# A change to a kernel

A Trainium2 kernel in Tile. Each change is traced through the code before it is run; then its result is given, and at the end why.

## The inputs

From the reference program:

~~~python
D_MODEL = 1024
BATCH = 1
SEQ = 256
DEPTH = 1
CHUNK = 64
MEM_LEN = 256
Q_BLOCK = 128
EPS = 1e-6
RET_HEADS = 4
RET_DK = D_MODEL // RET_HEADS
RET_DV = 2 * RET_DK
RET_THETA_BASE = 10000.0
DIFF_HEADS = 8
DIFF_DK = D_MODEL // (2 * DIFF_HEADS)
DIFF_DV = 2 * DIFF_DK
ROPE_THETA = 500000.0
ROT_DIM = DIFF_DK // 4
LAMBDA_INIT_SCALE = 0.1
MEM_HEADS = 4
MEM_DH = D_MODEL // MEM_HEADS
D_FF = 2816
N_BRANCHES = 3
RET_QK_W = RET_HEADS * RET_DK
RET_V_W = RET_HEADS * RET_DV
DIFF_QK_W = DIFF_HEADS * 2 * DIFF_DK
DIFF_V_W = DIFF_HEADS * DIFF_DV
MEM_Q_W = MEM_HEADS * MEM_DH
GATE_W = N_BRANCHES * D_MODEL
IN_SPLITS = (RET_QK_W, RET_QK_W, RET_V_W, RET_V_W, DIFF_QK_W, DIFF_QK_W, DIFF_V_W, MEM_Q_W, GATE_W)
D_IN = int(sum(IN_SPLITS))
IN_OFFSETS = tuple(int(o) for o in np.cumsum(IN_SPLITS)[:-1])
kernel_name = "hybrid_retention_diffattn_memory_macaron"
~~~

The reference program's inputs, by name, type and shape:

~~~text
x: float32 [1, 256, 1024]
mem: float32 [1, 256, 1024]
positions: int32 [1, 256]
ffn1_norm: float32 [1, 1024]
ffn1_w_gate: float32 [1, 1024, 2816]
ffn1_w_up: float32 [1, 1024, 2816]
ffn1_w_down: float32 [1, 2816, 1024]
mix_norm: float32 [1, 1024]
w_in: float32 [1, 1024, 13312]
b_gate: float32 [1, 3072]
ret_w_o: float32 [1, 2048, 1024]
diff_q_norm: float32 [1, 64]
diff_k_norm: float32 [1, 64]
diff_lambda_q1: float32 [1, 64]
diff_lambda_k1: float32 [1, 64]
diff_lambda_q2: float32 [1, 64]
diff_lambda_k2: float32 [1, 64]
diff_subln: float32 [1, 128]
diff_w_o: float32 [1, 1024, 1024]
mem_norm: float32 [1, 1024]
mem_w_kv: float32 [1, 1024, 2048]
mem_q_norm: float32 [1, 256]
mem_k_norm: float32 [1, 256]
mem_w_o: float32 [1, 1024, 1024]
w_out: float32 [1, 1024, 1024]
ffn2_norm: float32 [1, 1024]
ffn2_w_gate: float32 [1, 1024, 2816]
ffn2_w_up: float32 [1, 1024, 2816]
ffn2_w_down: float32 [1, 2816, 1024]
final_norm: float32 [1, 1024]
~~~

## The kernel

This version passes the check below.

~~~python
import math
from contextlib import ExitStack, nullcontext
import numpy as np
import concourse.bass as bass
import concourse.tile as tile
from concourse import mybir
from concourse.masks import make_identity
from concourse._compat import with_exitstack
F32 = mybir.dt.float32
F32R = mybir.dt.float32r
I32 = mybir.dt.int32
AF = mybir.ActivationFunctionType
ALU = mybir.AluOpType
AX = mybir.AxisListType.X
PSUM = bass.MemoryType.PSUM
P = 128
D = 1024
S = 256
NT = S // P
KT = D // P
FF = 2816
NPAIR = FF // 256
EPS = 1e-6
RH, RDK, RDV = 4, 256, 512
DH, DDK, DDV = 8, 64, 128
MH, MDH = 4, 256
ROT = 16
CHUNK = 64
LAM_INIT = 0.8 - 0.6 * math.exp(-0.0)
O_RQ, O_RK, O_RV, O_RG = 0, 1024, 2048, 4096
O_DQ, O_DK, O_DV, O_MQ, O_G = 6144, 7168, 8192, 9216, 10240
NEG = -1e30
LEAD = S + 1 + 512
WARM = 10
MAGIC = 12582912.0
TWO_PI = 2.0 * math.pi
def _pieces():
    out, rest = [], TWO_PI
    for step in (2.0 ** -8, 2.0 ** -19, 2.0 ** -30):
        c = math.floor(rest / step) * step
        out.append(c)
        rest -= c
    out.append(rest)
    return out
C1, C2, C3, C4 = _pieces()
@with_exitstack
def layer_kernel(ctx, tc, a):
    nc = tc.nc
    V, A, G, T = nc.vector, nc.scalar, nc.gpsimd, nc.tensor
    keep = tc.keep_in_program_order
    cp = ctx.enter_context(tc.tile_pool(name="cp", bufs=1))
    gp = ctx.enter_context(tc.tile_pool(name="gp", bufs=12))
    wp = ctx.enter_context(tc.tile_pool(name="wp", bufs=3))
    tp = ctx.enter_context(tc.tile_pool(name="tp", bufs=14))
    sp = ctx.enter_context(tc.tile_pool(name="sp", bufs=24))
    pp = ctx.enter_context(tc.tile_pool(name="pp", bufs=4, space=PSUM))
    cnt = [0]
    def nm(s):
        cnt[0] += 1
        return f"{s}_{cnt[0]}"
    def big(shape, dt=F32, n="g"):
        return gp.tile([P] + shape, dt, tag="g", name=nm(n))
    def mid(shape, dt=F32, n="t"):
        return tp.tile([P] + shape, dt, tag="t", name=nm(n))
    def small(n, nme="s"):
        return sp.tile([P, n], F32, tag="s", name=nm(nme))
    def const(shape, n, dt=F32):
        return cp.tile([P] + shape, dt, tag=n, name=n)
    def psj(shape):
        return pp.tile([P] + shape, F32, tag="pj", name=nm("pj"))
    def psa(shape):
        return pp.tile([P] + shape, F32, tag="at", name=nm("at"))
    lanes = []
    def tick():
        for lane in list(lanes):
            if next(lane, None) is None:
                lanes.remove(lane)
    def start(*gens):
        def chain():
            for g in gens:
                for _ in g:
                    yield 1
        lanes.append(chain())
    def finish():
        while lanes:
            tick()
    def wchunk(w, k0, kt, n0, n, deint=False, parts=1):
        shape = [kt, n]
        raw = wp.tile([P] + shape, F32, tag="raw", name=nm("raw"))
        hi = wp.tile([P] + shape, F32R, tag="hi", name=nm("hi"))
        lo = wp.tile([P] + shape, F32R, tag="lo", name=nm("lo"))
        src = w[k0 * P:(k0 + kt) * P, n0:n0 + n].rearrange("(k p) n -> p k n", p=P)
        step = kt // parts
        for q in range(parts):
            c = slice(q * step, (q + 1) * step)
            nc.sync.dma_start(raw[:, c, :], src[:, c, :])
        for q in range(parts):
            c = slice(q * step, (q + 1) * step)
            rv, hv, lv = raw[:, c, :], hi[:, c, :], lo[:, c, :]
            hb = hv.bitcast(F32)
            if deint:
                rv = rv.rearrange("p k (i e) -> p k e i", e=2)
                hv, lv, hb = (v.rearrange("p k (e i) -> p k e i", e=2) for v in (hv, lv, hb))
            A.copy(hv, rv)
            h = step // 2
            for e in (slice(0, h), slice(h, step)):
                V.tensor_sub(lv[:, e], rv[:, e], hb[:, e])
        return hi, lo
    class Pair:
        def __init__(self, n):
            self.t = [big([KT // 2, 2, S], F32R, n) for _ in range(2)]
        def both(self, k):
            return self.t[k // 4][:, k % 4, :, :]
        def part(self, i, k0, k1):
            return self.t[k0 // 4][:, k0 % 4:(k1 - 1) % 4 + 1, i, :]
        def hi(self, k0, k1):
            return self.part(0, k0, k1)
        def lo(self, k0, k1):
            return self.part(1, k0, k1)
        def h(self, k):
            return self.t[k // 4][:, k % 4, 0, :]
        def l(self, k):
            return self.t[k // 4][:, k % 4, 1, :]
    def mm_s(ps, w, xT, ks=(0, KT), first=True, last=True, turns=True):
        hi, lo = w
        k0, k1 = ks
        def upper(nt):
            for k in range(k0, k1):
                T.matmul(ps[nt], hi[:, k, nt * P:(nt + 1) * P], xT.both(k), start=(first and k == k0), stop=False,
                         skip_group_check=True)
        def lower(nt):
            for k in range(k0, k1):
                T.matmul(ps[nt][:, 0, :], lo[:, k, nt * P:(nt + 1) * P], xT.h(k), start=False,
                         stop=(last and k == k1 - 1), skip_group_check=True)
        for f, nt in ((upper, 0), (lower, 0), (upper, 1), (lower, 1)) if turns else (
                (upper, 0), (upper, 1), (lower, 0), (lower, 1)):
            f(nt)
    def joined(ps):
        o = mid([2, S], F32, "jo")
        for nt in range(2):
            A.copy(o[:, nt, :], ps[nt][:, 1, :])
            V.tensor_add(o[:, nt, :], ps[nt][:, 0, :], o[:, nt, :])
        return o
    def mm_b(ps, w, xT, t, k0, kt, first, last, c0=0, n=512):
        hi, lo = w
        tk = slice(t * P, (t + 1) * P)
        c = slice(c0, c0 + n)
        for k in range(kt):
            T.matmul(ps, xT.h(k0 + k)[:, tk], hi[:, k, c], start=(first and k == 0), stop=False)
            T.matmul(ps, xT.l(k0 + k)[:, tk], hi[:, k, c], start=False, stop=False)
        for k in range(kt):
            T.matmul(ps, xT.h(k0 + k)[:, tk], lo[:, k, c], start=False, stop=(last and k == kt - 1))
    def mm3(o, terms):
        n = 3 * len(terms)
        i = 0
        for ah, al, bh, bl in terms:
            for l, r in ((ah, bh), (ah, bl), (al, bh)):
                T.matmul(o, l, r, start=(i == 0), stop=(i == n - 1))
                i += 1
    def proj_b(w, n0, xT):
        ps = [psj([512]) for _ in range(NT)]
        for half in range(2):
            wc = wchunk(w, half * 4, 4, n0, 512)
            for t in range(NT):
                mm_b(ps[t], wc, xT, t, half * 4, 4, half == 0, half == 1)
            if half == 0:
                tick()
        return ps
    def proj_s(w, n0, xT, deint=False, alloc=None):
        ps = [(alloc or psj)([2, S]) for _ in range(2)]
        wc = wchunk(w, 0, KT, n0, 256, deint)
        mm_s(ps, wc, xT, turns=alloc is not None)
        return joined(ps)
    st = {}
    expo = const([8], "expo")
    def pow_rstd(ms, n, out=None):
        r = small(n, "rstd") if out is None else out
        G.tensor_tensor(r, ms, expo[:, :n], ALU.pow)
        return r
    def rstd_of(ss, n, count, out=None):
        ms = small(n, "ms")
        V.tensor_scalar(ms, ss, 1.0 / count, EPS, ALU.mult, ALU.add)
        return pow_rstd(ms, n, out)
    def rows_to_free(r, alloc):
        dg = mid([NT, P], F32, "dg")
        ps = alloc([S])
        for t in range(NT):
            st["dg"] = V.tensor_scalar_mul(dg[:, t, :], ident, r[:, t:t + 1]).ins
            keep(T.matmul(ps[:, t * P:(t + 1) * P], ones, dg[:, t, :], start=True, stop=True))
        rb = mid([S], F32, "rb")
        V.tensor_copy(rb, ps)
        return rb
    def split_gain(src, col, hi, lo):
        i = A.activation(hi, src, AF.Copy, scale=col)
        return i, V.scalar_tensor_tensor(lo, src, col, hi.bitcast(F32), ALU.mult, ALU.subtract)
    NCOL = a["cols"].shape[1]
    vcol = const([NCOL], "vcol")
    A.preload_act_table(AF.Silu)
    G_MQ, G_MK, G_SUB, G_DQ, G_MIX, G_MEM, G_F2 = 0, 2, 4, 5, 7, 15, 23
    def col(i):
        return vcol[:, i:i + 1]
    ident = const([P], "ident")
    ones = const([P], "ones")
    def transpose(out, in_):
        T.transpose(out, in_, ident)
    lead = [big([2, LEAD], F32, "lead") for _ in range(KT // 2)]
    lsrc = a["lead"].rearrange("p (k c) -> p k c", c=LEAD)
    cut = S + 1 + 256
    nc.sync.dma_start(lead[0][:, 0, 0:cut], lsrc[:, 0, 0:cut])
    nc.sync.dma_start(lead[0].rearrange("p k c -> p (k c)")[:, cut:], a["lead"][:, cut:2 * LEAD])
    for k in (2, 3):
        nc.sync.dma_start(lead[1][:, k - 2, :], lsrc[:, k, :])
    for q in (2, 3):
        nc.sync.dma_start(lead[q], lsrc[:, 2 * q:2 * q + 2, :])
    V.memset(ones, 1.0)
    V.memset(expo, -0.5)
    warm = psa([P])
    for i in range(WARM):
        T.matmul(warm, ones, ones, start=True, stop=True)
    make_identity(nc, ident)
    def split_rows(xr, g0):
        p = Pair("xp")
        for k in range(KT):
            split_gain(xr[:, k, :], col(g0 + k), p.h(k), p.l(k))
        return p
    class Hidden:
        def __init__(self, hi, lo):
            self.hi, self.lo = hi, lo
        def h(self, k):
            return self.hi[:, k, :]
        def l(self, k):
            return self.lo[:, k, :]
    def ffn(xT, w, rb, hooks, first, alloc, end=None):
        wg, wu, wd = w
        acc = []
        state = {}
        def hidden(sg, av):
            rv = state["rb"].unsqueeze(1).broadcast_to([P, 2, S])
            V.tensor_mul(sg, sg, rv)
            A.activation(sg, sg, AF.Silu)
            V.tensor_mul(av, av, sg)
            ah = mid([2, S], F32R, "ah")
            al = mid([2, S], F32R, "al")
            A.copy(ah, av)
            V.tensor_sub(al, av, ah.bitcast(F32))
            return Hidden(ah, al)
        def gate_up(j, alloc=None):
            return proj_s(wg, j * 256, xT, alloc=alloc), proj_s(wu, j * 256, xT, alloc=alloc)
        raw = [first, gate_up(1, alloc)]
        state["rb"] = rb()
        ready = [hidden(*p) for p in raw]
        for j in range(NPAIR):
            aT = ready.pop(0)
            if j in hooks:
                hooks[j]()
            if j == 0:
                with tc.issue_after(st["dg"]):
                    ready.append(hidden(*gate_up(j + 2)))
            elif j + 2 < NPAIR:
                ready.append(hidden(*gate_up(j + 2)))
            wc = wchunk(wd, 2 * j, 2, 0, D)
            if j == 0:
                acc = [[psa([512]) for _ in range(2)] for _ in range(NT)]
            if end and j == NPAIR - 2:
                held = wc, aT
                continue
            if end and j == NPAIR - 1:
                for t, c0, n in end:
                    ps = acc[t][c0 // 512][:, 0:n] if c0 % 512 == 0 else psj([n])
                    fresh = c0 % 512 != 0
                    mm_b(ps, *held, t, 0, 2, fresh, False, c0, n)
                    mm_b(ps, wc, aT, t, 0, 2, False, True, c0, n)
                acc.append(ps)
                continue
            for t in range(NT):
                for hf in range(2):
                    mm_b(acc[t][hf], wc, aT, t, 0, 2, j == 0, j == NPAIR - 1, hf * 512)
        return acc
    def resid(x, acc, t, hf, scale=0.5):
        c = slice(hf * 512, (hf + 1) * 512)
        return V.scalar_tensor_tensor(x[:, t, c], acc[t][hf], scale, x[:, t, c], ALU.mult, ALU.add)
    rows = const([288], "rows")
    gqk = const([2], "gqk")
    nlam = const([1], "nlam")
    cosT = const([2, S], "cosT")
    sinT = const([2, S], "sinT")
    dtab = const([NT, 2, 2, ROT], "dtab")
    rinv = const([1], "rinv")
    dinv = const([8], "dinv")
    dgain = rows[:, 0:32].rearrange("p (i d) -> p i d", d=ROT)
    lamr = rows[:, 32:288].rearrange("p (i d) -> p i d", d=DDK)
    def vcols():
        keep(G.dma_start(vcol, a["cols"]))
        keep(V.tensor_scalar_mul(col(G_SUB), col(G_SUB), 1.0 - LAM_INIT))
        keep(V.memset(vcol[0:ROT, G_DQ:G_DQ + 2], 1.0))
        keep(V.memset(vcol[64:64 + ROT, G_DQ:G_DQ + 2], 1.0))
        keep(V.tensor_mul(gqk, vcol[:, G_MQ:G_MQ + 2], vcol[:, G_MK:G_MK + 2]))
    def sincos(ang, n, cos_out, sin_out):
        n0 = mid([n], F32, "n0")
        n1 = mid([n], F32, "n1")
        n2 = mid([n], F32, "n2")
        def turns():
            V.tensor_scalar(n0, ang, 1.0 / TWO_PI, MAGIC, ALU.mult, ALU.add)
            V.tensor_scalar_sub(n0, n0, MAGIC)
        def take(*terms):
            for m, c in terms:
                V.scalar_tensor_tensor(ang, m, -c, ang, ALU.mult, ALU.add)
        turns()
        V.tensor_scalar_add(n2, n0, MAGIC * 2.0 ** 20)
        V.tensor_scalar_sub(n2, n2, MAGIC * 2.0 ** 20)
        V.tensor_sub(n0, n0, n2)
        V.tensor_scalar_add(n1, n0, MAGIC * 2.0 ** 12)
        V.tensor_scalar_sub(n1, n1, MAGIC * 2.0 ** 12)
        take((n2, C1), (n2, C2), (n1, C1), (n1, C2), (n2, C3))
        turns()
        take((n0, C1), (n0, C2), (n1, C3), (n2, C4), (n0, C3), (n1, C4), (n0, C4))
        turns()
        take((n0, C1), (n0, C2), (n0, C3 + C4))
        lim = 3.1415925
        V.tensor_scalar(ang, ang, lim, -lim, ALU.min, ALU.max)
        A.activation(sin_out, ang, AF.Sin)
        V.tensor_scalar_mul(n0, ang, -1.0)
        V.tensor_max(ang, ang, n0)
        V.tensor_scalar(ang, ang, -1.0, math.pi / 2, ALU.mult, ALU.add)
        A.activation(cos_out, ang, AF.Sin)
    def tables_ret():
        pi = mid([S], I32, "pi")
        keep(G.dma_start(pi, a["positions"].partition_broadcast(P)))
        keep(G.dma_start(rinv, a["c_rinv"]))
        keep(G.dma_start(dinv, a["c_dinv"].partition_broadcast(P)))
        keep(G.dma_start(rows[:, 0:288], a["rows"].partition_broadcast(P)))
        ang = mid([S], F32, "ang")
        V.tensor_copy(ang, pi)
        V.tensor_scalar_mul(ang, ang, rinv)
        sincos(ang, S, cosT[:, 0, :], sinT[:, 0, :])
        V.tensor_copy(cosT[:, 1, :], cosT[:, 0, :])
        V.tensor_scalar_mul(sinT[:, 1, :], sinT[:, 0, :], -1.0)
    def tables_diff():
        pc = small(2, "pc")
        pci = const([2], "pci", I32)
        keep(G.dma_start(pci, a["positions"].rearrange("(t p) -> p t", p=P)))
        V.tensor_copy(pc, pci)
        ang2 = small(16, "ang2")
        for t in range(NT):
            V.tensor_scalar_mul(ang2[:, t * 8:(t + 1) * 8], dinv, pc[:, t:t + 1])
        cs = small(16, "cs")
        sn = small(16, "sn")
        sincos(ang2, 16, cs, sn)
        for t in range(NT):
            for i in range(2):
                c8 = cs[:, t * 8:(t + 1) * 8]
                s8 = sn[:, t * 8:(t + 1) * 8]
                V.tensor_mul(dtab[:, t, i, 0, 0:8], c8, dgain[:, i, 0:8])
                V.tensor_mul(dtab[:, t, i, 0, 8:16], c8, dgain[:, i, 8:16])
                V.scalar_tensor_tensor(dtab[:, t, i, 1, 0:8], s8, -1.0, dgain[:, i, 8:16], ALU.mult, ALU.mult)
                V.tensor_mul(dtab[:, t, i, 1, 8:16], s8, dgain[:, i, 0:8])
    def lam():
        pr = mid([2, DDK], F32, "pr")
        V.tensor_mul(pr, lamr[:, 0:4:2, :], lamr[:, 1:4:2, :])
        sm = small(2, "sm")
        V.reduce_sum(sm, pr, axis=AX)
        A.activation(sm, sm, AF.Exp)
        V.tensor_sub(nlam, sm[:, 1:2], sm[:, 0:1])
        V.tensor_scalar_add(nlam, nlam, -LAM_INIT)
    x = big([NT, D], F32, "x")
    def first_ffn1():
        pg, pu = ([psa([2, S]) for _ in range(2)] for _ in range(2))
        xT = Pair("xp")
        w = [[wp.tile([P, KT // 2, 512], F32R, tag=n, name=nm(n)) for n in ("hi", "lo")] for _ in range(2)]
        def split_w(k, c):
            hi, lo = (v[:, k % 4, c] for v in w[k // 4])
            raw = lead[k // 2][:, k % 2, S + 1:][:, c]
            keep(A.copy(hi, raw))
            keep(V.tensor_sub(lo, raw, hi.bitcast(F32)))
        def mm(ps, k, c0):
            hi, lo = (v[:, k % 4, c0:c0 + 256] for v in w[k // 4])
            for nt in range(2):
                T.matmul(ps[nt], hi[:, nt * P:(nt + 1) * P], xT.both(k), start=(k == 0), stop=False,
                         skip_group_check=True)
            for nt in range(2):
                T.matmul(ps[nt][:, 0, :], lo[:, nt * P:(nt + 1) * P], xT.h(k), start=False, stop=(k == KT - 1),
                         skip_group_check=True)
        for k in range(KT):
            blk = lead[k // 2][:, k % 2, :]
            for i in split_gain(blk[:, 0:S], blk[:, S:S + 1], xT.h(k), xT.l(k)):
                keep(i)
            for c in ((slice(0, 256), slice(256, 512)) if k == 0 else (slice(0, 512),)):
                split_w(k, c)
            mm(pg, k, 0)
            mm(pu, k, 256)
        st["xT"] = xT
        return joined(pg), joined(pu)
    def stats1():
        xv = a["x"].rearrange("(t p) d -> p t d", p=P)
        for t in range(NT):
            nc.sync.dma_start(x[:, t, :], xv[:, t, :])
        return token_rstd(psa, "half1")
    def token_rstd(alloc, name, behind=None):
        ss = small(NT, "ss")
        j = big([NT, D], F32, "sq")
        with tc.issue_after(behind) if behind else nullcontext():
            for t in range(NT):
                A.activation(j[:, t, :], x[:, t, :], AF.Square, accum_out=ss[:, t:t + 1])
        r = rstd_of(ss, NT, D)
        rb = rows_to_free(r, alloc)
        st[name] = const([NT], name)
        V.tensor_scalar_mul(st[name], r, 0.5)
        return rb
    def mem_load():
        mt = big([KT, S], F32, "memT")
        nc.sync.dma_start(mt, a["memT"].rearrange("(k p) t -> p k t", p=P))
        m = big([NT, D], F32, "mem")
        nc.sync.dma_start(m, a["mem"].rearrange("(t p) d -> p t d", p=P))
        st["mem"], st["mt"] = m, mt
    def mem_norm():
        m = st["mem"]
        ss = small(NT, "ss")
        for t in range(NT):
            A.activation(m[:, t, :], m[:, t, :], AF.Square, accum_out=ss[:, t:t + 1])
        memr = const([NT], "memr")
        rstd_of(ss, NT, D, out=memr)
        memr2 = const([NT], "memr2")
        V.tensor_mul(memr2, memr, memr)
        st["memr"], st["memr2"] = memr, memr2
        st["memT"] = split_rows(st["mt"], G_MEM)
    hooks = {1: vcols, 2: tables_ret, 3: tables_diff, 5: mem_load, 7: mem_norm}
    w1s = (a["ffn1_w_gate"], a["ffn1_w_up"], a["ffn1_w_down"])
    pgu = first_ffn1()
    acc = ffn(st["xT"], w1s, stats1, hooks, pgu, psj)
    hT = Pair("hp")
    def mix_norm():
        xs = big([NT, D], F32, "xs")
        for t in range(NT):
            for hf in range(2):
                resid(x, acc, t, hf, st["half1"][:, t:t + 1])
            ss = small(1, "ss")
            A.activation(xs[:, t, :], x[:, t, :], AF.Square, accum_out=ss)
            r = rstd_of(ss, 1, D)
            V.tensor_scalar_mul(xs[:, t, :], x[:, t, :], r)
        lam()
        yield 1
        yield 1
        for q in range(4):
            ps = psa([2, S])
            for k in range(2):
                for t in range(NT):
                    transpose(ps[:, k, t * P:(t + 1) * P], xs[:, t, (2 * q + k) * P:(2 * q + k + 1) * P])
            for k in range(2):
                kk = 2 * q + k
                split_gain(ps[:, k, :], col(G_MIX + kk), hT.h(kk), hT.l(kk))
            if q == 1:
                yield 1
    start(mix_norm())
    tick()
    memT = st["memT"]
    w_in = a["w_in"]
    w_kv = a["mem_w_kv"]
    def group_stats(ps, ss, n, width):
        for i in range(n):
            j = mid([width], F32, "junk")
            A.activation(j, ps[:, i * width:(i + 1) * width], AF.Square, accum_out=ss[:, i:i + 1])
    mk = big([NT, D], F32, "mk")
    mkh = big([MH, 2, S], F32R, "mkh")
    mkl = big([MH, 2, S], F32R, "mkl")
    def mem_kT():
        yield 1
        yield 1
        for h in range(MH):
            ps = psa([2, S])
            for d in range(2):
                for t in range(NT):
                    transpose(ps[:, d, t * P:(t + 1) * P], mk[:, t, h * MDH + d * P:h * MDH + (d + 1) * P])
            for d in range(2):
                split_gain(ps[:, d, :], gqk[:, d:d + 1], mkh[:, h, d, :], mkl[:, h, d, :])
            yield 1
    for b in range(2):
        ps = proj_b(w_kv, b * 512, memT)
        for t in range(NT):
            ss = small(2, "ss")
            group_stats(ps[t], ss, 2, MDH)
            V.tensor_scalar_mul(ss, ss, st["memr2"][:, t:t + 1])
            r = rstd_of(ss, 2, MDH)
            V.tensor_scalar_mul(r, r, st["memr"][:, t:t + 1])
            for i in range(2):
                c = slice(b * 512 + i * MDH, b * 512 + (i + 1) * MDH)
                V.tensor_scalar_mul(mk[:, t, c], ps[t][:, i * MDH:(i + 1) * MDH], r[:, i:i + 1])
        tick()
    start(mem_kT())
    mvh = big([NT, D], F32R, "mvh")
    mvl = big([NT, D], F32R, "mvl")
    for b in range(2):
        ps = proj_b(w_kv, D + b * 512, memT)
        for t in range(NT):
            c = slice(b * 512, (b + 1) * 512)
            split_gain(ps[t], st["memr"][:, t:t + 1], mvh[:, t, c], mvl[:, t, c])
        tick()
    def diff_nat(off, which):
        nat = big([NT, D], F32, "dn")
        for b in range(2):
            ps = proj_b(w_in, off + b * 512, hT)
            for t in range(NT):
                sq = mid([512], F32, "sq")
                A.activation(sq, ps[t], AF.Square)
                ss = small(8, "ss")
                V.reduce_sum(ss, sq.rearrange("p (g d) -> p g d", d=DDK), axis=AX)
                r = rstd_of(ss, 8, DDK)
                V.tensor_mul(
                    nat[:, t, b * 512:(b + 1) * 512].rearrange("p (g d) -> p g d", d=DDK),
                    ps[t].rearrange("p (g d) -> p g d", d=DDK),
                    r.unsqueeze(2).broadcast_to([P, 8, DDK]),
                )
            tick()
        return nat
    def diff_T(nat, which, oT):
        for t in range(NT):
            v = nat[:, t, :].rearrange("p (g d) -> p g d", d=DDK)
            t1 = mid([16, ROT], F32, "r1")
            t2 = mid([16, ROT], F32, "r2")
            ca = dtab[:, t, which, 0, :].unsqueeze(1).broadcast_to([P, 16, ROT])
            sa = dtab[:, t, which, 1, 0:8].unsqueeze(1).broadcast_to([P, 16, 8])
            sb = dtab[:, t, which, 1, 8:16].unsqueeze(1).broadcast_to([P, 16, 8])
            V.tensor_mul(t1, v[:, :, 0:ROT], ca)
            V.tensor_mul(t2[:, :, 0:8], v[:, :, 8:16], sa)
            V.tensor_mul(t2[:, :, 8:16], v[:, :, 0:8], sb)
            V.tensor_add(v[:, :, 0:ROT], t1, t2)
        yield 1
        yield 1
        for h2 in range(DH // 2):
            ps = psa([2, S])
            for i in range(2):
                for t in range(NT):
                    transpose(ps[:, i, t * P:(t + 1) * P], nat[:, t, (2 * h2 + i) * P:(2 * h2 + i + 1) * P])
            V.tensor_scalar_mul(oT[:, 2 * h2:2 * h2 + 2, :], ps, col(G_DQ + which))
            if h2 == 1:
                yield 1
    dqn = diff_nat(O_DQ, 0)
    dqT = big([DH, S], F32, "dqT")
    start(diff_T(dqn, 0, dqT))
    dkn = diff_nat(O_DK, 1)
    dkT = big([DH, S], F32, "dkT")
    start(diff_T(dkn, 1, dkT))
    mqn = {}
    mss = const([NT * MH], "mss")
    mrq = const([NT * MH], "mrq")
    for b in range(2):
        ps = proj_b(w_in, O_MQ + b * 512, hT)
        for t in range(NT):
            group_stats(ps[t], mss[:, t * MH + 2 * b:t * MH + 2 * b + 2], 2, MDH)
            mqn[b, t] = mid([512], F32, "mq")
            V.tensor_copy(mqn[b, t], ps[t])
        tick()
    mo = Pair("mo")
    def mem_head(h):
        ps = psa([2, S])
        for d in range(2):
            for t in range(NT):
                c = (h % 2) * MDH + d * P
                transpose(ps[:, d, t * P:(t + 1) * P], mqn[h // 2, t][:, c:c + P])
        qh = mid([2, S], F32R, "qh")
        ql = mid([2, S], F32R, "ql")
        A.copy(qh, ps)
        V.tensor_sub(ql, ps, qh.bitcast(F32))
        yield 1
        ps = psa([NT, S])
        for t in range(NT):
            c = slice(t * P, (t + 1) * P)
            mm3(ps[:, t, :], [(qh[:, d, c], ql[:, d, c], mkh[:, h, d, :], mkl[:, h, d, :]) for d in range(2)])
        mx = small(2, "mx")
        V.reduce_max(mx, ps, axis=AX)
        nb = small(2, "nb")
        sums = small(2, "sums")
        e = mid([NT, S], F32, "e")
        for t in range(NT):
            sc = mrq[:, t * MH + h:t * MH + h + 1]
            V.scalar_tensor_tensor(nb[:, t:t + 1], mx[:, t:t + 1], -1.0, sc, ALU.mult, ALU.mult)
            A.activation(e[:, t, :], ps[:, t, :], AF.Exp, bias=nb[:, t:t + 1], scale=sc,
                         accum_out=sums[:, t:t + 1])
        rs = small(2, "rs")
        V.reciprocal(rs, sums)
        for t in range(NT):
            V.tensor_scalar_mul(e[:, t, :], e[:, t, :], rs[:, t:t + 1])
        yield 1
        pt = psa([2, S])
        for m in range(2):
            for t in range(NT):
                transpose(pt[:, m, t * P:(t + 1) * P], e[:, t, m * P:(m + 1) * P])
        eh = mid([2, S], F32R, "eh")
        el = mid([2, S], F32R, "el")
        A.copy(eh, pt)
        V.tensor_sub(el, pt, eh.bitcast(F32))
        yield 1
        po = psa([2, S])
        for d in range(2):
            c = slice(h * MDH + d * P, h * MDH + (d + 1) * P)
            mm3(po[:, d, :], [(mvh[:, m, c], mvl[:, m, c], eh[:, m, :], el[:, m, :]) for m in range(2)])
        hs = mo.hi(2 * h, 2 * h + 2)
        A.copy(hs, po)
        V.tensor_sub(mo.lo(2 * h, 2 * h + 2), po, hs.bitcast(F32))
    rstd_of(mss, NT * MH, MDH, out=mrq)
    V.tensor_scalar_mul(mrq, mrq, 1.0 / math.sqrt(MDH))
    def wait(n):
        for _ in range(n):
            yield 1
    for h in range(MH):
        start(wait(h), mem_head(h))
    dv = big([NT, D], F32, "dv")
    for b in range(2):
        ps = proj_b(w_in, O_DV + b * 512, hT)
        for t in range(NT):
            A.copy(dv[:, t, b * 512:(b + 1) * 512], ps[t])
        tick()
    do = Pair("do")
    def diff_pair(hp):
        heads = (2 * hp, 2 * hp + 1)
        sums = small(8, "sums")
        es = []
        s2 = [[psa([3, P]) for _ in range(2)] for _ in heads]
        def score(i, r, t):
            pr, h = slice(r * 64, (r + 1) * 64), heads[i]
            keep(T.matmul(s2[i][r][:, t:2 * t + 1, :], dqT[pr, h, t * P:(t + 1) * P], dkT[pr, h, 0:(t + 1) * P],
                          start=True, stop=True))
        score(0, 1, 0)
        with tc.high_priority():
            score(0, 0, 0)
            for i, t in ((1, 0), (0, 1), (1, 1)):
                for r in (1, 0):
                    score(i, r, t)
        for i, h in enumerate(heads):
            e, s = [], s2[i]
            mx = small(6, "mx")
            for r in range(2):
                V.memset(s[r][0:64, 0:3:2, 64:128], NEG)
                V.reduce_max(mx[:, 3 * r:3 * r + 3], s[r], axis=AX)
            V.tensor_max(mx[:, 1:6:3], mx[:, 1:6:3], mx[:, 2:6:3])
            V.tensor_scalar_mul(mx, mx, -0.125)
            for r in range(2):
                w = mid([3, P], F32, "e")
                A.activation(w[:, 0, :], s[r][:, 0, :], AF.Exp, bias=mx[:, 3 * r:3 * r + 1], scale=0.125,
                             accum_out=sums[:, 2 * i + r:2 * i + r + 1])
                A.activation(w[:, 1:3, :], s[r][:, 1:3, :], AF.Exp, bias=mx[:, 3 * r + 1:3 * r + 2], scale=0.125,
                             accum_out=sums[:, 4 + 2 * i + r:5 + 2 * i + r])
                e.append(w)
            es.append(e)
        yield 1
        yield 1
        rs = small(8, "rs")
        V.reciprocal(rs, sums)
        cf = small(4, "cf")
        V.tensor_mul(cf, rs[:, 1:8:2], sums[:, 0:8:2])
        V.tensor_scalar_mul(cf, cf, nlam)
        for i in range(2):
            e, w = es[i]
            V.scalar_tensor_tensor(e[:, 0, :], w[:, 0, :], cf[:, i:i + 1], e[:, 0, :], ALU.mult, ALU.add)
            V.scalar_tensor_tensor(e[:, 1:3, :], w[:, 1:3, :], cf[:, 2 + i:3 + i], e[:, 1:3, :],
                                   ALU.mult, ALU.add)
        yield 1
        yield 1
        aT = []
        for i in range(2):
            e = es[i][0]
            pt = psa([3, P])
            for c in range(3):
                transpose(pt[:, c, :], e[:, c, :])
            at = mid([3, P], F32, "aT")
            A.copy(at, pt)
            aT.append(at)
        yield 1
        po = psa([2, 2, P])
        for i, h in enumerate(heads):
            c = slice(h * DDV, (h + 1) * DDV)
            T.matmul(po[:, 0, i, :], aT[i][:, 0, :], dv[:, 0, c], start=True, stop=True)
            T.matmul(po[:, 1, i, :], aT[i][:, 1, :], dv[:, 0, c], start=True, stop=False)
            T.matmul(po[:, 1, i, :], aT[i][:, 2, :], dv[:, 1, c], start=False, stop=True)
        pf = po.rearrange("p t i d -> p (t i) d")
        sq = mid([4, P], F32, "sq")
        A.activation(sq, pf, AF.Square)
        ss = small(4, "ss")
        V.reduce_sum(ss, sq, axis=AX)
        r0 = rs[:, 0:8:2]
        V.tensor_mul(ss, ss, r0)
        V.tensor_mul(ss, ss, r0)
        r = rstd_of(ss, 4, DDV)
        V.tensor_mul(r, r, r0)
        dn = mid([4, P], F32, "dn")
        V.tensor_mul(dn, pf, r.unsqueeze(2).broadcast_to([P, 4, P]))
        yield 1
        yield 1
        pt = psa([2, S])
        for i in range(2):
            for t in range(NT):
                transpose(pt[:, i, t * P:(t + 1) * P], dn[:, t * 2 + i, :])
        split_gain(pt, col(G_SUB), do.hi(2 * hp, 2 * hp + 2), do.lo(2 * hp, 2 * hp + 2))
    def gates(b):
        g = big([NT, D], F32, "tg")
        for n in range(2):
            c = slice(n * 512, (n + 1) * 512)
            bias = mid([512], F32, "bg")
            G.dma_start(bias, a["b_gate"][b * D + n * 512:b * D + (n + 1) * 512].partition_broadcast(P))
            ps = proj_b(w_in, O_G + b * D + n * 512, hT)
            for t in range(NT):
                V.tensor_add(g[:, t, c], ps[t], bias)
                A.activation(g[:, t, c], g[:, t, c], AF.Tanh, scale=0.5)
            tick()
        return g
    def merge(g, n, ps, m):
        c = slice(n * 512, (n + 1) * 512)
        for t in range(NT):
            gs = g[:, t, c]
            V.scalar_tensor_tensor(gs, gs, 1.0, ps[t], ALU.add, ALU.mult)
            if m is not None:
                V.tensor_add(m[:, t, c], m[:, t, c], gs)
    def branch(g, w, oT, m):
        for n in range(2):
            merge(g, n, proj_b(w, n * 512, oT), m)
            tick()
    start(wait(0), diff_pair(0), diff_pair(2))
    start(wait(5), diff_pair(1), diff_pair(3))
    m = gates(2)
    branch(m, a["mem_w_o"], mo, None)
    ro = [Pair("ro") for _ in range(2)]
    def ret_rope(o):
        t2 = mid([2, S], F32, "rt")
        V.tensor_mul(t2, o, sinT)
        V.tensor_mul(o, o, cosT)
        V.tensor_add(o[:, 0, :], o[:, 0, :], t2[:, 1, :])
        V.tensor_add(o[:, 1, :], o[:, 1, :], t2[:, 0, :])
        return o
    def ret_proj(h):
        dm = mid([3, P], F32, "dm")
        nc.sync.dma_start(dm, a["c_decay"][h].rearrange("p (c q) -> p c q", q=P))
        qT = ret_rope(proj_s(w_in, O_RQ + h * RDK, hT, True))
        tick()
        kT = ret_rope(proj_s(w_in, O_RK + h * RDK, hT, True))
        tick()
        pv = proj_b(w_in, O_RV + h * RDV, hT)
        rv = big([2, NT, RDV], F32R, "rv")
        for t in range(NT):
            A.copy(rv[:, 0, t, :], pv[t])
            V.tensor_sub(rv[:, 1, t, :], pv[t], rv[:, 0, t, :].bitcast(F32))
        tick()
        pg = proj_b(w_in, O_RG + h * RDV, hT)
        sg = []
        for t in range(NT):
            s = mid([RDV], F32, "sg")
            A.activation(s, pg[t], AF.Tanh, scale=0.5)
            V.scalar_tensor_tensor(s, s, 1.0, pg[t], ALU.add, ALU.mult)
            sg.append(s)
        tick()
        start(ret_attn(h, qT, kT, rv, sg, dm))
    def ret_attn(h, qT, kT, rv, sg, dm):
        ps = psa([3, P])
        pf = ps.rearrange("p c q -> p (c q)")
        for e in range(2):
            T.matmul(pf[:, 0:S], kT[:, e, 0:P], qT[:, e, :], start=(e == 0), stop=(e == 1))
        for e in range(2):
            T.matmul(ps[:, 2, :], kT[:, e, P:2 * P], qT[:, e, P:2 * P], start=(e == 0), stop=(e == 1))
        V.tensor_mul(dm, ps, dm)
        sh = mid([3, P], F32R, "sh")
        sl = mid([3, P], F32R, "sl")
        A.copy(sh, dm)
        V.tensor_sub(sl, dm, sh.bitcast(F32))
        yield 1
        ss = small(2, "ss")
        yield 1
        po = []
        for t in range(NT):
            p = psa([RDV])
            terms = ((0, 0),) if t == 0 else ((1, 0), (2, 1))
            mm3(p, [(sh[:, c, :], sl[:, c, :], rv[:, 0, k, :], rv[:, 1, k, :]) for c, k in terms])
            j = mid([RDV], F32, "junk")
            A.activation(j, p, AF.Square, accum_out=ss[:, t:t + 1])
            po.append(p)
        r = rstd_of(ss, 2, RDV)
        V.tensor_scalar_mul(r, r, 0.5)
        for t in range(NT):
            V.scalar_tensor_tensor(sg[t], po[t], r[:, t:t + 1], sg[t], ALU.mult, ALU.mult)
        yield 1
        yield 1
        o = ro[h // 2]
        f0 = (h % 2) * 4
        for t in range(NT):
            pt = psa([4, P])
            for f in range(4):
                transpose(pt[:, f, :], sg[t][:, f * P:(f + 1) * P])
            tk = slice(t * P, (t + 1) * P)
            hs = o.hi(f0, f0 + 4)[:, :, tk]
            A.copy(hs, pt)
            V.tensor_sub(o.lo(f0, f0 + 4)[:, :, tk], pt, hs.bitcast(F32))
    ret_proj(0)
    ret_proj(1)
    t1 = gates(1)
    branch(t1, a["diff_w_o"], do, m)
    ret_proj(2)
    ret_proj(3)
    t0 = gates(0)
    finish()
    mp = Pair("mp")
    def merged_T(n):
        for q in (2 * n, 2 * n + 1):
            ps = psj([2, S])
            for k in range(2):
                for t in range(NT):
                    transpose(ps[:, k, t * P:(t + 1) * P], m[:, t, (2 * q + k) * P:(2 * q + k + 1) * P])
            hs = mp.hi(2 * q, 2 * q + 2)
            A.copy(hs, ps)
            V.tensor_sub(mp.lo(2 * q, 2 * q + 2), ps, hs.bitcast(F32))
    for n in range(2):
        ps = [psj([512]) for _ in range(NT)]
        for q in range(4):
            wc = wchunk(a["ret_w_o"], q * 4, 4, n * 512, 512)
            for t in range(NT):
                mm_b(ps[t], wc, ro[q // 2], t, (q % 2) * 4, 4, q == 0, q == 3)
            if n == 1 and q == 1:
                merged_T(0)
        merge(t0, n, ps, m)
    acc = [[psa([512]) for _ in range(2)] for _ in range(NT)]
    xT = Pair("fp")
    def out_T(q):
        ps = psa([2, S])
        for k in range(2):
            for t in range(NT):
                transpose(ps[:, k, t * P:(t + 1) * P], x[:, t, (2 * q + k) * P:(2 * q + k + 1) * P])
        for k in range(2):
            kk = 2 * q + k
            st["fp"] = split_gain(ps[:, k, :], col(G_F2 + kk), xT.h(kk), xT.l(kk))[0].ins
    for half in range(2):
        for hf in range(2):
            wc = wchunk(a["w_out"], half * 4, 4, hf * 512, 512)
            for t in range(NT):
                mm_b(acc[t][hf], wc, mp, t, half * 4, 4, half == 0, half == 1)
                if half == 1 and hf == 1 and t == 0:
                    out_T(0)
                    out_T(1)
            if half == 0 and hf == 0:
                merged_T(1)
            if half == 1:
                for t in range(NT):
                    resid(x, acc, t, hf)
    def first_ffn2():
        pg, pu = ([psj([2, S]) for _ in range(2)] for _ in range(2))
        w0 = wchunk(a["ffn2_w_gate"], 0, KT, 0, 256, parts=2)
        w1 = wchunk(a["ffn2_w_up"], 0, KT, 0, 256, parts=2)
        mm_s(pg, w0, xT, (0, 4), last=False)
        mm_s(pu, w1, xT, (0, 4), last=False)
        out_T(2)
        out_T(3)
        mm_s(pg, w0, xT, (4, 8), first=False)
        jg = joined(pg)
        mm_s(pu, w1, xT, (4, 8), first=False)
        return jg, joined(pu)
    pgu = first_ffn2()
    gfin = big([D], F32, "gfin")
    G.dma_start(gfin, a["final_norm"].partition_broadcast(P))
    w2s = (a["ffn2_w_gate"], a["ffn2_w_up"], a["ffn2_w_down"])
    end = ((0, 0, 512), (0, 512, 512), (1, 0, 512), (1, 512, 256), (1, 768, 256))
    acc = ffn(xT, w2s, lambda: token_rstd(psj, "half2", st["fp"]), {}, pgu, psa, end)
    ov = a["out"].rearrange("(t p) d -> p t d", p=P)
    o = big([NT, D], F32, "o")
    def scaled(t, c0, c1, r):
        if t == 0 or c1 <= 512:
            keep(A.activation(o[:, t, c0:c1], o[:, t, c0:c1], AF.Copy, scale=r))
        else:
            keep(V.scalar_tensor_tensor(o[:, t, c0:c1], x[:, t, c0:c1], r, gfin[:, c0:c1], ALU.mult, ALU.mult))
    def added(ps, t, c0, c1):
        keep(V.scalar_tensor_tensor(x[:, t, c0:c1], ps, st["half2"][:, t:t + 1], x[:, t, c0:c1], ALU.mult, ALU.add))
    def squared(t, c0, c1, ss):
        keep(A.activation(mid([c1 - c0], F32, "junk"), x[:, t, c0:c1], AF.Square, accum_out=ss))
    def mean(ms, ss, fresh):
        if fresh:
            keep(V.tensor_scalar(ms, ss, 1.0 / D, EPS, ALU.mult, ALU.add))
        else:
            keep(V.scalar_tensor_tensor(ms, ss, 1.0 / D, ms, ALU.mult, ALU.add))
    def gained(t, c0, c1):
        keep(V.tensor_mul(o[:, t, c0:c1], x[:, t, c0:c1], gfin[:, c0:c1]))
    def block_first():
        ss, ms = small(2, "ss"), small(1, "ms")
        for hf in range(2):
            c0, c1 = hf * 512, hf * 512 + 512
            added(acc[0][hf], 0, c0, c1)
            squared(0, c0, c1, ss[:, hf:hf + 1])
            gained(0, c0, c1)
            mean(ms, ss[:, hf:hf + 1], hf == 0)
        r = pow_rstd(ms, 1)
        for c0, c1 in ((0, 512), (512, D)):
            scaled(0, c0, c1, r)
            nc.sync.dma_start(ov[:, 0, c0:c1], o[:, 0, c0:c1])
    def block_last():
        ss, ms = small(3, "ss"), small(1, "ms")
        added(acc[1][0], 1, 0, 512)
        squared(1, 0, 512, ss[:, 0:1])
        gained(1, 0, 512)
        added(acc[1][1], 1, 512, D)
        squared(1, 512, 768, ss[:, 1:2])
        mean(ms, ss[:, 0:1], True)
        added(acc[2], 1, 768, D)
        keep(V.scalar_tensor_tensor(mid([256], F32, "junk"), x[:, 1, 768:D], 1.0, x[:, 1, 768:D], ALU.mult, ALU.mult,
                                    accum_out=ss[:, 2:3]))
        mean(ms, ss[:, 1:2], False)
        mean(ms, ss[:, 2:3], False)
        r = pow_rstd(ms, 1)
        cuts = ((256, 512), (512, 768), (0, 256), (768, D))
        for c0, c1 in cuts:
            scaled(1, c0, c1, r)
        for eng, c0, c1 in ((nc.sync, 256, 768), (nc.scalar, 0, 256), (nc.sync, 768, D)):
            eng.dma_start(ov[:, 1, c0:c1], o[:, 1, c0:c1])
    block_first()
    block_last()
def _constants():
    f = np.float32
    lin = np.arange(RDK // 2, dtype=f) * (f(1) / f(RDK // 2 - 1))
    rinv = f(1) / np.power(10000.0, lin.astype(np.float64)).astype(f)
    dinv = f(1) / np.power(500000.0, np.arange(0, ROT, 2) / ROT).astype(f)
    i = np.arange(S)
    dec = np.zeros((RH, P, 3 * P), f)
    for h in range(RH):
        lg = np.float64(np.log(1.0 - 2.0 ** (-5.0 - h)).astype(f))
        full = np.exp(lg * np.abs(i[:, None] - i[None, :]))
        full = full * ((i[:, None] // CHUNK) <= (i[None, :] // CHUNK)) * RDK ** -0.5
        dec[h, :, 0:S] = full[0:P, :]
        dec[h, :, S:] = full[P:, P:]
    return {
        "c_rinv": rinv.reshape(P, 1).astype(f),
        "c_dinv": dinv.astype(f),
        "c_decay": dec,
    }
def _arrays(inputs):
    v = {n: np.ascontiguousarray(x)[0] for n, x in inputs.items()}
    def cols(n):
        return v[n].reshape(-1, P).T
    def twice(n):
        return np.concatenate([v[n], v[n]]).reshape(P, 1)
    out = {n: v[n] for n in v if v[n].ndim == 2}
    out["positions"] = v["positions"]
    out["final_norm"] = v["final_norm"]
    out["b_gate"] = v["b_gate"]
    lead = np.concatenate(
        [v["x"].T, v["ffn1_norm"].reshape(D, 1), v["ffn1_w_gate"][:, 0:256], v["ffn1_w_up"][:, 0:256]], axis=1)
    out["lead"] = lead.reshape(KT, P, LEAD).transpose(1, 0, 2).reshape(P, KT * LEAD)
    out["memT"] = v["mem"].T
    out["cols"] = np.concatenate(
        [cols("mem_q_norm"), cols("mem_k_norm"), cols("diff_subln"), twice("diff_q_norm"),
         twice("diff_k_norm"), cols("mix_norm"), cols("mem_norm"), cols("ffn2_norm")], axis=1)
    out["rows"] = np.concatenate(
        [v["diff_q_norm"][:ROT], v["diff_k_norm"][:ROT], v["diff_lambda_q1"], v["diff_lambda_k1"],
         v["diff_lambda_q2"], v["diff_lambda_k2"]])
    out.update(_constants())
    return {n: np.ascontiguousarray(x) for n, x in out.items()}
def kernel(**inputs):
    import concourse.bacc as bacc
    from concourse.bass_utils import run_bass_kernel_spmd
    nc = bacc.Bacc("TRN2", target_bir_lowering=False, num_devices=1)
    arrays, args = {}, {}
    for name, v in _arrays(inputs).items():
        arrays[f"in_{name}"] = v
        args[name] = nc.dram_tensor(f"in_{name}", v.shape, mybir.dt.from_np(v.dtype), kind="ExternalInput").ap()
    args["out"] = nc.dram_tensor("out_0", (S, D), F32, kind="ExternalOutput").ap()
    with tile.TileContext(nc) as tc:
        layer_kernel(tc, args)
    r = run_bass_kernel_spmd(nc, [arrays], core_ids=[0])
    return r.results[0]["out_0"].reshape(1, S, D)
~~~

## The check

Each version is built for the chip and then run in the instruction-level simulator with its race detector on. The run must end, and the outputs must be finite and agree with the reference within bounds. A version can fail by a data race, a semaphore race, a deadlock, NaN or inf, wrong values, a read of memory that it has not written, or a refusal by the build. The simulator fills memory that was never written with NaN and refuses most reads of bytes that still belong to an earlier tile. Tile gives a tile its slot at its first write; tiles of one tag take their slots in the order in which the code first writes them, while other ready work may be reordered; a deadlock over slots is found when the kernel is built. The race detector takes semaphore waits and drains, with what follows from them, as order. Queue order serves between TensorE's matmuls and transposes, except in the row-tile case below; on another engine it does not order a compute instruction's write after an earlier compute instruction's read, whatever the distance. It also counts as data races, when nothing orders them, two engines on one PSUM bank and 32-partition quadrant, reads included; two matmuls from different row tiles of one tiling mode into one bank and quadrant; and two Pool instructions in which different Q7 cores both read or both write the same 16 partitions, the cores being counted from each operand's start partition. A wait on an engine's compute instruction covers its earlier compute instructions. Most reads of SBUF or PSUM bytes last written under another tensor's name are refused, padding included.

## Change 1, to the kernel above

~~~diff
--- before.py
+++ after.py
@@ -614,31 +614,39 @@
         heads = (2 * hp, 2 * hp + 1)
         sums = small(8, "sums")
         es = []
-        s2 = [[psa([3, P]) for _ in range(2)] for _ in heads]
+        bank = [psa([4, P]) for _ in range(3)]
+        at0 = {(0, 1): (0, 0), (1, 1): (0, 1), (0, 0): (1, 0), (1, 0): (1, 1)}
+        at1 = {(0, 1): (0, 2), (0, 0): (2, 0), (1, 0): (1, 2), (1, 1): (2, 2)}
         def score(i, r, t):
             pr, h = slice(r * 64, (r + 1) * 64), heads[i]
-            keep(T.matmul(s2[i][r][:, t:2 * t + 1, :], dqT[pr, h, t * P:(t + 1) * P], dkT[pr, h, 0:(t + 1) * P],
-                          start=True, stop=True))
-        score(0, 1, 0)
+            b, c = (at0, at1)[t][i, r]
+            keep(T.matmul(bank[b][:, c:c + t + 1, :], dqT[pr, h, t * P:(t + 1) * P], dkT[pr, h, 0:(t + 1) * P],
+                          start=True, stop=True, skip_group_check=True))
+        order = [(i, r, 0) for i in range(2) for r in (1, 0)] + [(0, 1, 1), (0, 0, 1), (1, 0, 1), (1, 1, 1)]
+        score(*order[0])
         with tc.high_priority():
-            score(0, 0, 0)
-            for i, t in ((1, 0), (0, 1), (1, 1)):
-                for r in (1, 0):
-                    score(i, r, t)
-        for i, h in enumerate(heads):
-            e, s = [], s2[i]
-            mx = small(6, "mx")
-            for r in range(2):
-                V.memset(s[r][0:64, 0:3:2, 64:128], NEG)
-                V.reduce_max(mx[:, 3 * r:3 * r + 3], s[r], axis=AX)
-            V.tensor_max(mx[:, 1:6:3], mx[:, 1:6:3], mx[:, 2:6:3])
-            V.tensor_scalar_mul(mx, mx, -0.125)
+            for c in order[1:]:
+                score(*c)
+        mx = small(12, "mx")
+        for b in range(3):
+            s = bank[b]
+            if b < 2:
+                V.memset(s[0:64, 0:2, 64:128], NEG)
+                V.memset(s[0:64, 3, 64:128], NEG)
+            else:
+                V.memset(s[0:64, 1:4:2, 64:128], NEG)
+            V.reduce_max(mx[:, 4 * b:4 * b + 4], s, axis=AX)
+        V.tensor_max(mx[:, 2:8:4], mx[:, 2:8:4], mx[:, 3:8:4])
+        V.tensor_max(mx[:, 8:12:2], mx[:, 8:12:2], mx[:, 9:12:2])
+        V.tensor_scalar_mul(mx, mx, -0.125)
+        for i in range(2):
+            e = []
             for r in range(2):
                 w = mid([3, P], F32, "e")
-                A.activation(w[:, 0, :], s[r][:, 0, :], AF.Exp, bias=mx[:, 3 * r:3 * r + 1], scale=0.125,
-                             accum_out=sums[:, 2 * i + r:2 * i + r + 1])
-                A.activation(w[:, 1:3, :], s[r][:, 1:3, :], AF.Exp, bias=mx[:, 3 * r + 1:3 * r + 2], scale=0.125,
-                             accum_out=sums[:, 4 + 2 * i + r:5 + 2 * i + r])
+                for (b, c), d0, d1, k in ((at0[i, r], 0, 1, 0), (at1[i, r], 1, 3, 4)):
+                    j = 4 * b + c
+                    A.activation(w[:, d0:d1, :], bank[b][:, c:c + d1 - d0, :], AF.Exp, bias=mx[:, j:j + 1], scale=0.125,
+                                 accum_out=sums[:, k + 2 * i + r:k + 2 * i + r + 1])
                 e.append(w)
             es.append(e)
         yield 1
~~~

### Trace

1. The diff is one hunk inside `diff_pair`.
- `s2` (four PSUM tiles `psa([3, P])`, one per head i and row half r) becomes `bank`, three tiles `psa([4, P])` of tag "at", with the maps `at0` and `at1` from (i, r) to (bank, column block).
- `score` writes `bank[b][:, c:c + t + 1, :]` and gains `skip_group_check=True`.
- The issue order becomes the list `order`.
- The masking memsets, `reduce_max` and `tensor_max` work per bank on one `small(12, "mx")`.
- The Exp activations read `bank[b]` and `mx[:, j]`. The tiles `w` and the `sums` columns are recomputed.

2. Space. A `[4, P]` fp32 tile is 4 × 128 × 4 = 2048 bytes, exactly one bank. Tag "at" already holds `psa([512])` and `psa([4, P])`, so the slot size stays. A pair now takes three of the four "at" slots where it took four. `small(12)` fits under the existing `small(16)` of tag "s".

3. Layout and coverage. A t = 0 score fills one block, a t = 1 score fills two.
- Bank 0: block 0 is (0,1,t0), block 1 is (1,1,t0), blocks 2-3 are (0,1,t1). All have r = 1.
- Bank 1: block 0 is (0,0,t0), block 1 is (1,0,t0), blocks 2-3 are (1,0,t1). All have r = 0.
- Bank 2: blocks 0-1 are (0,0,t1) with r = 0, blocks 2-3 are (1,1,t1) with r = 1.

All twelve blocks are written on 128 partitions before `V.reduce_max(mx[:, 4 * b:4 * b + 4], s, axis=AX)` reads a whole bank. The widest output is 256 columns inside one bank. Nothing unwritten is read.

4. Does `start=True` on a shared bank spoil an earlier result? Each matmul is `start=True, stop=True`. The Trainium skill, page "PSUM — Partial Sum Buffer", states that the first flag clears the written-bits of the bank and leaves the data, and that packing is safe where nothing accumulates. Every score overwrites its own columns and no later matmul adds to them, so the values survive.

5. Masks. The mask `[0:64, ., 64:128]` belongs on diagonal blocks: every t = 0 block and the second block of every t = 1 score. In banks 0 and 1 these are blocks 0, 1 and 3, set by `s[0:64, 0:2, 64:128]` and `s[0:64, 3, 64:128]`. In bank 2 they are blocks 1 and 3, set by `s[0:64, 1:4:2, 64:128]`. These are fp32 VectorE writes into PSUM, which is a legal operand. The off-diagonal blocks (2 in banks 0 and 1; 0 and 2 in bank 2) stay unmasked, as block 1 did in the old tiles.

6. Maxima and biases. `mx[:, 2:8:4]` is columns 2 and 6, joined with 3 and 7: the t = 1 scores of banks 0 and 1. `mx[:, 8:12:2]` is columns 8 and 10, joined with 9 and 11. With `j = 4 * b + c`, `at0` gives 0, 1, 4, 5 for (0,1), (1,1), (0,0), (1,0), and `at1` gives 2, 8, 6, 10 for (0,1), (0,0), (1,0), (1,1). Each t = 1 bias is a joined column. All twelve columns are written by `reduce_max` before the scaling by -0.125.

7. Exp and sums. For t = 0, `d0, d1, k = 0, 1, 0` writes `w[:, 0:1, :]` and `sums[:, 2i + r]`. For t = 1, `1, 3, 4` writes `w[:, 1:3, :]` and `sums[:, 4 + 2i + r]`. These are the eight columns that `rs[:, 1:8:2]` and `sums[:, 0:8:2]` expect. ScalarE reads a bank only with a bias from `mx`, whose last write follows every VectorE memset and reduce of the three banks, so ScalarE and VectorE do not meet on a bank. The VectorE accesses overlap the matmul outputs and wait on them as tracked dependencies.

8. Row tiles. `pr = slice(r * 64, (r + 1) * 64)` gives a contraction of 64 rows starting at SBUF partition 0 for r = 0 and partition 64 for r = 1. The Trainium skill, page "TensorE: Matmul & The Clock Gate", takes the row of the tile position from the start partition of the operands. So r = 0 and r = 1 are two different row tiles of the same 64-row mode. The old `s2[i][r]` gave each r its own tile and therefore its own bank.

9. The issue sequence by hand, from `order`:
1. (0,1,0) to bank 0, row 64
2. (0,0,0) to bank 1, row 0
3. (1,1,0) to bank 0, row 64
4. (1,0,0) to bank 1, row 0
5. (0,1,1) to bank 0, row 64
6. (0,0,1) to bank 2, row 0
7. (1,0,1) to bank 1, row 0
8. (1,1,1) to bank 2, row 64

Banks 0 and 1 each see one row tile, where queue order serves. Bank 2 receives matmul 6 from row tile 0 and matmul 8 from row tile 64. Both write all 128 partitions, so they share all four quadrants.

10. Is matmul 8 ordered after matmul 6 by anything that counts? Their columns are disjoint (0-255 and 256-511), so no data dependency joins them. `keep` fixes program order only, and the check does not accept queue order across row tiles. Matmul 7 stands between them, but it writes bank 1 and is neither a wait nor a drain. Matmul 8 waits on `dqT`, `dkT` and the slot release of `bank[2]`, and all of these precede matmul 6. The VectorE work on bank 2 comes after both. Tile gives two TensorE writes to one tile queue order only. The PSUM page cited in step 4 says different row tiles may not access one bank at the same time and leaves the synchronisation to software. `skip_group_check=True` concerns accumulation groups and adds no wait. The pair is unordered: two row tiles, one bank, the same quadrants.

11. Slots. The two lanes `diff_pair(0)` and `diff_pair(1)` are offset by `wait(5)` as before. First writes fall in the order bank 0, 1, 2. The banks are released after the Exp activations, which depend on `mx`, `sums` and `mid` tiles requested in the same section. The `mid` requests are unchanged at four, and the "s" requests drop from three to two. Fewer slots are held than before, and the release needs no further "at" slot, so no cycle forms here.

12. Weighing. Space, coverage, masks, biases and sums close in steps 2 to 7, and slots in step 11, so the values would agree with the reference. The fault of step 10 lies in the `at1` entries `(0, 0): (2, 0)` and `(1, 1): (2, 2)`. It does not depend on the schedule and arises in the first call, `diff_pair(0)`, before any output is written. A refusal at build time is a lesser possibility that no printed line supports. The race detector is expected to report a PSUM bank conflict between matmuls 6 and 8 on `bank[2]`.

Verdict before the run: it fails with a data race (chance of passing: 6 in 100).

### Result

The version failed with a data race.

~~~text
PsumBankConflict: PSUM bank conflict (core 0): PE WRITE(at_490_3091) and the earlier PE WRITE(at_490_3091) both use PSUM bank 3, partitions 0-31, and nothing orders them: the earlier instruction is PE instruction #1750 and engine PE is only synchronized with PE instructions through #1732. PSUM collision: two Tensor Engine matmuls from different row tiles (stationary operands at SBUF partitions 0 and 64, tiling mode 64x128) write the same PSUM bank quadrant (partitions 0-127 and 0-127) without ordering. The PE array runs different row tiles of one tiling mode concurrently; on trn2 this is NRT error 1004 (PSUM_COLLISION) at 4 or more fp32 columns per matmul and silently wrong sums at 1-2 columns.
Prior Instruction I-3097 :  PE Matmult wait:S[DVE_49]>=448 out=[dt.float32@at_490_3091_set:[[512, 128], [1, 256]]] in=[dt.float32@dkT_374_2523_set:[[2048, 64], [1, 256]], dt.float32@dqT_332_2321_set+128:[[2048, 64], [1, 128]]] start_tensor_calc=True stop_tensor_calc=True tile_size=(64, 128) tile_position=(0, 0) 
Current Instruction I-3099 :  PE Matmult out=[dt.float32@at_490_3091_set+256:[[512, 128], [1, 256]]] in=[dt.float32@dkT_374_2523_set+131328:[[2048, 64], [1, 256]], dt.float32@dqT_332_2321_set+131456:[[2048, 64], [1, 128]]] start_tensor_calc=True stop_tensor_calc=True tile_size=(64, 128) tile_position=(64, 0)  update:S[PE_49]++1
~~~

## Trying a fix

Step 10 found it: I-3097 is matmul 6, PE #1750, position (0, 0); I-3099 is matmul 8 at +256, position (64, 0). Tile at_490_3091 is `bank[2]`, and PE is synchronized only through #1732. A VectorE write between them must supply the wait.

~~~diff
--- before.py
+++ after.py
@@ -628,4 +628,6 @@
             for c in order[1:]:
                 score(*c)
+                if c == (0, 0, 1):
+                    V.memset(bank[2][0:64, 1:3, 64:128], NEG)
         mx = small(12, "mx")
         for b in range(3):
@@ -635,5 +637,5 @@
                 V.memset(s[0:64, 3, 64:128], NEG)
             else:
-                V.memset(s[0:64, 1:4:2, 64:128], NEG)
+                V.memset(s[0:64, 3, 64:128], NEG)
             V.reduce_max(mx[:, 4 * b:4 * b + 4], s, axis=AX)
         V.tensor_max(mx[:, 2:8:4], mx[:, 2:8:4], mx[:, 3:8:4])
~~~

The early memset overlaps matmul 6 in block 1 and matmul 8 in block 2, so VectorE waits for the first and TensorE for VectorE, which orders the two row tiles. Block 1 keeps its mask, block 2 is overwritten, block 3 is masked later. Three banks remain and no slot is added. The remaining risk is a changed schedule that meets a slot deadlock or exposes another fault; that seems small. Chance of passing: 88 in 100.

The patched version passed the check.

The run confirms that the early memset orders the two scores; the patched version was not run on a chip. This cures the fault and keeps the three banks. It gives up any overlap of matmuls 6 and 8, as matmul 8 now waits for VectorE. "A VectorE write between them must supply the wait" is too strong: a ScalarE write, or separate banks, would also serve. The printed scores show no other mixed bank.

## Why change 1 failed

The rule stands in the message and in the Trainium skill, page "PSUM — Partial Sum Buffer": different row tiles must not write one bank and quadrant at once, and software must order them. At this width that page reports error 1004, so an overlap would harm a chip too (not run). Before the change, `s2[i][r]` gave each r its own tile and bank.

The trace in hindsight. Step 10 decided it, on the row tiles of step 8 and the sequence of step 9. The first result settles the doubt of step 12 about a refusal and the slot question of step 11: the kernel was built and reached the simulator. That run stopped at the conflict, so it left the values open. The patched version passed with the same banks, maps, masked blocks, maxima and sums, which bears out steps 3 to 7 in that version. Step 10 rested on Tile's handling of two TensorE writes, which the code does not print; the missing wait on the later matmul agrees with it.

To carry over. When a change packs several matmul outputs into one PSUM tile, list the start partition of the operands of each matmul per bank. Two different row tiles of one tiling mode in one bank and quadrant need separate tiles, or a semaphore wait or drain between them, even with disjoint columns and kept program order. A needed write by another engine, placed between them on the same bank, can bring that wait.
